# A change to a kernel

A Trainium2 kernel in Tile. Each change is traced through the code before it is run; then its result is given, and at the end why.

## The reference

~~~python
import jax, jax.numpy as jnp
from jax import lax
import numpy as np
D_MODEL = 1024
BATCH = 1
SEQ = 1024
DEPTH = 1
HEAD_DIM = 64
HEADS_PER_GROUP = 4
DILATED_GROUPS = ((128, 1), (512, 4), (2048, 16))
N_GROUPS = len(DILATED_GROUPS)
N_ATTN_HEADS = N_GROUPS * HEADS_PER_GROUP
ATTN_WIDTH = N_ATTN_HEADS * HEAD_DIM
ATTN_OUT_WIDTH = HEADS_PER_GROUP * HEAD_DIM
ROT_DIM = HEAD_DIM // 4
ROPE_THETA = 500000.0
BLOCK = 128
POOL_WINDOWS = (2, 4, 8, 16)
POOL_GROUP_WIDTH = 128
POOL_WIDTH = len(POOL_WINDOWS) * POOL_GROUP_WIDTH
N_BRANCHES = 2
IN_WIDTH = 3 * ATTN_WIDTH + POOL_WIDTH + N_BRANCHES * D_MODEL
D_FF = 2816
RMS_EPS = 1e-6
kernel_name = "hybrid_dilated_attn_pool_macaron_block"
def rms_norm(x, g):
    xf = x.astype(jnp.float32)
    y = xf * lax.rsqrt(jnp.mean(xf * xf, axis=-1, keepdims=True) + RMS_EPS)
    return (y * g.astype(jnp.float32)).astype(x.dtype)
def swiglu(x, w1, w3, w2):
    return (jax.nn.silu(x @ w1) * (x @ w3)) @ w2
def rope_tables(seq):
    pos = jnp.arange(seq, dtype=jnp.float32)
    inv = ROPE_THETA ** (-jnp.arange(0, ROT_DIM, 2, dtype=jnp.float32) / ROT_DIM)
    ang = pos[:, None] * inv[None, :]
    return jnp.cos(ang), jnp.sin(ang)
def apply_partial_rope(x, cos, sin):
    xf = x.astype(jnp.float32)
    half = ROT_DIM // 2
    x1, x2 = xf[..., :half], xf[..., half:ROT_DIM]
    c, s = cos[None, :, None, :], sin[None, :, None, :]
    out = jnp.concatenate([x1 * c - x2 * s, x2 * c + x1 * s, xf[..., ROT_DIM:]], axis=-1)
    return out.astype(x.dtype)
def dilated_window_attention(q, k, v, window, dilation):
    B, S, H, Dh = q.shape
    r = dilation
    L = S // r
    n_back = window // r
    nb = -(-L // BLOCK)
    Lp = nb * BLOCK
    def to_blocks(t):
        t = t.reshape(B, L, r, H, Dh).transpose(0, 2, 1, 3, 4)
        t = jnp.pad(t, ((0, 0), (0, 0), (0, Lp - L), (0, 0), (0, 0)))
        return t.reshape(B, r, nb, BLOCK, H, Dh)
    def band(t):
        prev = jnp.pad(t[:, :, :-1], ((0, 0), (0, 0), (1, 0), (0, 0), (0, 0), (0, 0)))
        return jnp.concatenate([prev, t], axis=3)
    qb = to_blocks(q)
    kk = band(to_blocks(k))
    vv = band(to_blocks(v))
    s = jnp.einsum('brnqhd,brnkhd->brnhqk', qb, kk).astype(jnp.float32) * (Dh ** -0.5)
    qi = jnp.arange(BLOCK)[:, None]
    kj = jnp.arange(2 * BLOCK)[None, :]
    dist = qi + BLOCK - kj
    key_pos = (jnp.arange(nb)[:, None, None] - 1) * BLOCK + kj[None]
    allowed = (dist >= 0)[None] & (dist <= n_back)[None] & (key_pos >= 0)
    s = jnp.where(allowed[None, None, :, None], s, -jnp.inf)
    m = jnp.max(s, axis=-1, keepdims=True)
    p = jnp.exp(s - m)
    l = jnp.sum(p, axis=-1, keepdims=True)
    o = jnp.einsum('brnhqk,brnkhd->brnqhd', p, vv.astype(jnp.float32)) / jnp.swapaxes(l, 3, 4)
    lse = (m + jnp.log(l))[..., 0]
    o = o.reshape(B, r, Lp, H, Dh)[:, :, :L].transpose(0, 2, 1, 3, 4).reshape(B, S, H, Dh)
    lse = lse.transpose(0, 1, 2, 4, 3).reshape(B, r, Lp, H)[:, :, :L].transpose(0, 2, 1, 3).reshape(B, S, H)
    return o, lse
def dilated_mixture_attention(q, k, v):
    B, S = q.shape[:2]
    cos, sin = rope_tables(S)
    q = apply_partial_rope(q, cos, sin)
    k = apply_partial_rope(k, cos, sin)
    outs, lses = [], []
    for g, (window, dilation) in enumerate(DILATED_GROUPS):
        hs = slice(g * HEADS_PER_GROUP, (g + 1) * HEADS_PER_GROUP)
        o, lse = dilated_window_attention(q[:, :, hs], k[:, :, hs], v[:, :, hs], window, dilation)
        outs.append(o)
        lses.append(lse)
    alpha = jax.nn.softmax(jnp.stack(lses, axis=0), axis=0)
    o = jnp.sum(alpha[..., None] * jnp.stack(outs, axis=0), axis=0)
    return o.reshape(B, S, ATTN_OUT_WIDTH).astype(v.dtype)
def multiscale_pool(p, w_pool, pool_scale):
    B, S, C = p.shape
    pf = p.astype(jnp.float32)
    cs0 = jnp.concatenate([jnp.zeros((B, 1, C), jnp.float32), jnp.cumsum(pf, axis=1)], axis=1)
    outs = []
    for gi, win in enumerate(POOL_WINDOWS):
        cs = slice(gi * POOL_GROUP_WIDTH, (gi + 1) * POOL_GROUP_WIDTH)
        c = cs0[..., cs]
        lagged = jnp.pad(c[:, :S - win + 1], ((0, 0), (win - 1, 0), (0, 0)))
        cnt = jnp.minimum(jnp.arange(1, S + 1), win).astype(jnp.float32)[None, :, None]
        outs.append((c[:, 1:] - lagged) / cnt - pf[..., cs])
    d = jnp.stack(outs, axis=2).astype(p.dtype)
    y = jnp.einsum('bsgc,gcd->bsgd', d, w_pool).reshape(B, S, C)
    return y * pool_scale
def setup_inputs(seed: int = 0) -> dict:
    key = jax.random.key(seed)
    ks = jax.random.split(key, 20)
    f32 = jnp.float32
    def nrm(k, shape, fan_in):
        return jax.random.normal(k, shape, f32) * (fan_in ** -0.5)
    def gain(k, shape):
        return 1.0 + 0.02 * jax.random.normal(k, shape, f32)
    L = DEPTH
    return {
        "x": jax.random.normal(ks[0], (BATCH, SEQ, D_MODEL), f32),
        "ffn1_norm": gain(ks[1], (L, D_MODEL)),
        "ffn1_w1": nrm(ks[2], (L, D_MODEL, D_FF), D_MODEL),
        "ffn1_w3": nrm(ks[3], (L, D_MODEL, D_FF), D_MODEL),
        "ffn1_w2": nrm(ks[4], (L, D_FF, D_MODEL), D_FF),
        "mix_norm": gain(ks[5], (L, D_MODEL)),
        "w_in": nrm(ks[6], (L, D_MODEL, IN_WIDTH), D_MODEL),
        "w_branch_attn": nrm(ks[7], (L, ATTN_OUT_WIDTH, D_MODEL), ATTN_OUT_WIDTH),
        "w_branch_pool": nrm(ks[8], (L, POOL_WIDTH, D_MODEL), POOL_WIDTH),
        "pool_w": nrm(ks[9], (L, len(POOL_WINDOWS), POOL_GROUP_WIDTH, POOL_GROUP_WIDTH), POOL_GROUP_WIDTH),
        "pool_scale": gain(ks[10], (L, POOL_WIDTH)),
        "w_out": nrm(ks[11], (L, D_MODEL, D_MODEL), D_MODEL),
        "ffn2_norm": gain(ks[12], (L, D_MODEL)),
        "ffn2_w1": nrm(ks[13], (L, D_MODEL, D_FF), D_MODEL),
        "ffn2_w3": nrm(ks[14], (L, D_MODEL, D_FF), D_MODEL),
        "ffn2_w2": nrm(ks[15], (L, D_FF, D_MODEL), D_FF),
        "final_norm": gain(ks[16], (D_MODEL,)),
    }
def reference(x, ffn1_norm, ffn1_w1, ffn1_w3, ffn1_w2, mix_norm, w_in, w_branch_attn, w_branch_pool,
              pool_w, pool_scale, w_out, ffn2_norm, ffn2_w1, ffn2_w3, ffn2_w2, final_norm):
    B, S, D = x.shape
    h = x
    for l in range(DEPTH):
        h = h + 0.5 * swiglu(rms_norm(h, ffn1_norm[l]), ffn1_w1[l], ffn1_w3[l], ffn1_w2[l])
        u = rms_norm(h, mix_norm[l])
        proj = u @ w_in[l]
        o = 0
        q = proj[..., o:o + ATTN_WIDTH].reshape(B, S, N_ATTN_HEADS, HEAD_DIM); o += ATTN_WIDTH
        k = proj[..., o:o + ATTN_WIDTH].reshape(B, S, N_ATTN_HEADS, HEAD_DIM); o += ATTN_WIDTH
        v = proj[..., o:o + ATTN_WIDTH].reshape(B, S, N_ATTN_HEADS, HEAD_DIM); o += ATTN_WIDTH
        pz = proj[..., o:o + POOL_WIDTH]; o += POOL_WIDTH
        gates = jax.nn.sigmoid(proj[..., o:o + N_BRANCHES * D_MODEL].reshape(B, S, N_BRANCHES, D_MODEL))
        y_attn = dilated_mixture_attention(q, k, v) @ w_branch_attn[l]
        y_pool = multiscale_pool(pz, pool_w[l], pool_scale[l]) @ w_branch_pool[l]
        merged = gates[:, :, 0] * y_attn + gates[:, :, 1] * y_pool
        h = h + merged @ w_out[l]
        h = h + 0.5 * swiglu(rms_norm(h, ffn2_norm[l]), ffn2_w1[l], ffn2_w3[l], ffn2_w2[l])
    return rms_norm(h, final_norm)
_drawn_inputs = setup_inputs
def setup_inputs(seed=0):
    import zlib
    import numpy as np
    out = dict(_drawn_inputs(seed))
    spreads = {}
    factors = {'ffn1_norm': 6.117,
     'mix_norm': 5.766,
     'pool_scale': 17.093,
     'ffn2_norm': 24.269,
     'final_norm': 8.19}
    for name, (base, spread) in spreads.items():
        noise = np.random.default_rng([zlib.crc32(name.encode()), seed]).standard_normal(out[name].shape)
        drawn = base * np.exp(spread * noise) if base else spread * noise
        out[name] = __import__('jax').numpy.asarray(drawn.astype(out[name].dtype))
    for name, factor in factors.items():
        out[name] = (out[name] * factor).astype(out[name].dtype)
    return out
~~~

## The kernel

This version passes the check below. Parts that the changes do not touch are left out, as marked.

~~~python
import math
from contextlib import ExitStack
import numpy as np
import concourse.bass as bass
import concourse.tile as tile
from concourse import mybir
from concourse._compat import with_exitstack
F32 = mybir.dt.float32
F32R = mybir.dt.float32r
AF = mybir.ActivationFunctionType
OP = mybir.AluOpType
AX = mybir.AxisListType
P = 128
S = 1024
D = 1024
NT = S // P
KT = D // P
# ... lines 18 to 20 left out
HALF = 512
HD = 64
# ... lines 23 to 36 left out
class Stream:
    def __init__(self, nc, pool):
        self.nc, self.pool = nc, pool
        self.pieces, self.tiles = [], {}
        self.depth = self.n_loaded = self.n_used = self.n_back = self.end = 0
    def load(self):
        while self.n_loaded < min(self.end, self.n_back + self.depth):
            j = self.n_loaded
            src, shape, *place = self.pieces[j]
            t = self.pool.tile([P, 1024], F32, tag="raw", bufs=RAW_BUFS, name=f"raw{j}") if not place else place[0](f"raw{j}")
            n = math.prod(shape)
            v = t[:, :n]
            if len(shape) == 2:
                v = v.rearrange("p (a c) -> p a c", a=shape[0])
            if len(shape) == 3:
                a = v.rearrange("p (a k c) -> p a k c", a=shape[0], k=shape[1])
                for k in range(shape[1]):
                    self.nc.sync.dma_start(a[:, :, k], src[:, :, k])
            else:
                self.nc.sync.dma_start(v, src)
            self.tiles[j] = v
            self.n_loaded += 1
    def get(self):
        j = self.n_used
        self.n_used += 1
        return self.tiles.pop(j)
    def back(self, n=1):
        self.n_back += n
        self.load()
NPAIR = NFT // 2
PAIRS = [slice(j, min(j + 2, NPAIR)) for j in range(0, NPAIR, 2)]
# ... lines 68 to 70 left out
DOWN = [
    Product(2, ((0, 1), (1, 1), OP.subtract), [(0, 1), (1, 1)], [(0, 1)], [((0, 1), 1), ((1, 1), 1)]),
    Product(4, ((1, 1),), [], [], [((0, 0), -1), ((0, 1), 1)]),
    Product(0, ((0, 0), (1, 1), OP.add), [(0, 0)], [(1, 1)], [((0, 0), 1), ((1, 1), 1)]),
    Product(3, ((1, 0), (0, 0), OP.subtract), [(1, 0)], [(0, 0)], [((0, 0), 1), ((1, 0), 1)]),
# ... lines 76 to 86 left out
def three(hi_lo_l, hi_lo_r):
    lh, ll = hi_lo_l
    rh, rl = hi_lo_r
    return ((lh, rh), (lh, rl), (ll, rh))
# ... lines 91 to 119 left out
):
    nc = tc.nc
    ve, ac, gp, pe = nc.vector, nc.scalar, nc.gpsimd, nc.tensor
# ... lines 123 to 129 left out
    def bank(tag, name):
        return psum.tile([P, HALF], F32, tag=tag, name=name)
# ... lines 132 to 150 left out
    raws = Stream(nc, keep)
    def ffn_pieces(w1, w3, w2, ahead):
# ... lines 153 to 155 left out
        raws.pieces += [(w[2 * j + i], (1024,), *spare(j, i)) for j, w, i in order]
        by = w2.rearrange("(j o p) c -> o p j c", o=2, p=P)
        for m in DOWN:
            for js in PAIRS:
                for k, n in m.loads:
                    raws.pieces.append((by[k][:, js, n * HALF:(n + 1) * HALF], (js.stop - js.start, HALF)))
# ... lines 162 to 173 left out
    def w_o_block(kn, s):
        k, n = kn
        return w_o_by[k][:, 2 * s:2 * s + 2, n * HALF:(n + 1) * HALF], (2, HALF)
    LATE = [([(pool_w, (512,))], None, 512)] + [([(w_ab[d], (768,))], None, 768) for d in range(KT)]
    late_o = {}
    for m, pr in enumerate(DOWN):
        for s in range(2):
            if m > 0 and len(pr.right) > 1:
                late_o[m, s] = len(LATE)
                LATE.append(([w_o_block(kn, s) for kn in pr.right[:2]], pr.right[2], 1024))
    late_w = [dram.tile([P, 2, late[2]], F32, name=f"late_w{i}") for i, late in enumerate(LATE)]
    ffn_pieces(w1a, w3a, w2a, 3)
    blocks_of = [mix_blocks(*m) for m in MIX]
    raws.pieces += [b[0] for b in blocks_of[:AHEAD]]
    for q, b in enumerate(blocks_of):
        raws.pieces += b[1:] if q < AHEAD else b
        if q < len(LATE):
            raws.pieces += LATE[q][0]
    raws.end = len(raws.pieces)
    ffn_pieces(w1b, w3b, w2b, 2)
    inv = {}
    def squares(t, out):
        inv[t] = small.tile([P, 2], F32, tag="nst", name=f"nst_{t}")
        ac.activation(out, h[t], AF.Square, accum_out=inv[t][:, 0:1])
    def inverse(t):
        st = inv[t]
        ve.tensor_scalar(st[:, 0:1], st[:, 0:1], 1.0 / D, EPS, op0=OP.mult, op1=OP.add)
        gp.tensor_tensor(st[:, 1:2], st[:, 0:1], mhalf, op=OP.pow)
    def scaled(t, out, gain):
        ve.scalar_tensor_tensor(out, h[t], inv.pop(t)[:, 1:2], gain, op0=OP.mult, op1=OP.mult)
    def scaled_part(t, c, gain):
        ve.scalar_tensor_tensor(h[t][:, c], h[t][:, c], inv[t][:, 1:2], gain[:, c], op0=OP.mult, op1=OP.mult)
    def norm_rows(t, gain, name, alloc=row):
        y = alloc(f"hn_{name}{t}")
        squares(t, y)
        inverse(t)
        scaled(t, y, gain)
        return y
    SUMS = ("t4", "b22", "b11", "t2", "b21", "t3", "t1")
    LOWS, HIGHS = slice(0, HALF), slice(HALF, S)
    def sums_of_x(pool, name, order, **kw):
        return {
            s: tuple(pool.tile([P, 4, HALF], F32R, name=f"x{part}_{s}_{name}", **kw) for part in ("hi", "lo"))
            for s in order
        }
    class Sevens:
        def __init__(self, name, X, fw, fs=None):
            self.name, self.X, self.fw, self.fs = name, X, fw, fs or fw
# ... lines 222 to 241 stand in the diff
            self.sv, self.n = sv, n
            self.a = []
            self.bank, self.w = {}, {}
# ... lines 245 to 251 stand in the diff
            a21, a22 = self.a[2:] or (None, None)
            n, half_tile = self.n, self.sv.half_tile
            if m == 1:
                src = a11
            elif m == 2:
                src = a12
            elif m == 4:
                src = a22
            elif m == 6:
                self.s1 = half_tile("s", f"{n}1")
                ve.tensor_tensor(self.s1, a21, a22, op=OP.add)
                self.s2 = half_tile("s", f"{n}2")
                ve.tensor_tensor(self.s2, self.s1, a11, op=OP.subtract)
                src = self.s2
            elif m == 7:
                src = half_tile("s", f"{n}3")
                ve.tensor_tensor(src, a11, a21, op=OP.subtract)
            elif m == 5:
                src = self.s1
# ... lines 271 to 277 stand in the diff
            w, n = self.w.pop(m), self.n
            x = {1: "b11", 2: "b21", 3: "b22", 4: "t4", 5: "t1", 6: "t2", 7: "t3"}[m]
            key = {1: "x", 2: "x", 5: "v", 3: "v"}.get(m, m)
            if m not in (2, 3):
                self.bank[key] = bank("mm" if key in ("x", "v") else "acc", f"u_{self.sv.name}{n}{m}")
            self.sv.product(self.bank[key], w, x, start=m not in (2, 3))
            if m == 3 and back:
                raws.back(2)
            return self.bank[key]
    class Rows:
        def __init__(self, X, what, src, t, tag="acc"):
            q = t % 4
            self.hi, self.lo = (v[:, :, q * P:(q + 1) * P] for v in X[what])
            p = bank(tag, f"x_{what}_{t}")
            self.p = p.rearrange("p (k q) -> p k q", k=4)
            for k in range(4):
                pe.transpose(self.p[:, k, :], src[:, k * P:(k + 1) * P], ident)
            ac.activation(self.hi, self.p, AF.Copy)
        def lower(self):
            ve.tensor_tensor(self.lo, self.p, self.hi.bitcast(F32), op=OP.subtract)
# ... lines 298 to 307 stand in the diff
            self.banks[i] = self.todo[i][0].run(self.todo[i][1])
        def run(self, high, after, first=0):
            X = self.sv.X
            y = high(4, 1)
            for t in range(4, NT):
                i = first + 2 * (t - 4)
                k = i + 1
                self.product(i)
                if t + 1 < NT:
                    high(t + 1, 0)
                lo = self.low[t - 4]
                b11, b21, b12, b22 = lo[:, LOWS], lo[:, HIGHS], y[:, LOWS], y[:, HIGHS]
                s = Rows(X, "b22", b22, t)
                t1, t3 = b11, b21
                t2, t4 = (self.sv.half_tile("s", f"{n}_{t}") for n in ("t2", "t4"))
                ve.tensor_tensor(t1, b12, b11, op=OP.subtract)
                ve.tensor_tensor(t2, b22, t1, op=OP.subtract)
                ve.tensor_tensor(t4, t2, b21, op=OP.subtract)
                gp.tensor_tensor(t3, b22, b12, op=OP.subtract)
                s.lower()
                self.operand(i + 2)
                self.out(i)
                self.product(k)
                self.operand(k + 2)
                rs = [Rows(X, what, src, t) for what, src in (("t1", t1), ("t2", t2), ("t4", t4), ("t3", t3))]
                if t + 1 < NT:
                    y = high(t + 1, 1)
                for r in rs:
                    r.lower()
                self.out(k)
                after(t)
                if t >= NT - 2:
                    self.more(t - NT + 2)
    class Pair:
        def __init__(self, sv, j, sums, early=False, spare=False):
            self.sv, self.j, self.sums = sv, j, sums
            self.place_of = [h_tile if spare else tmp, h_tile if early else tmp]
            self.u2 = (lambda n: h_tile(f"u2_{n}")[:, :HALF]) if spare else (lambda n: sv.half_tile("u", n))
            self.y = []
            self.A, self.B = Quad(sv, f"{j}a"), Quad(sv, f"{j}b")
            self.u = {}
        def place(self, row, cols):
            while len(self.y) <= row:
                self.y.append(self.place_of[len(self.y)](f"y_{self.sv.name}{self.j}_{len(self.y)}"))
# ... lines 352 to 356 left out
        def a_out(self, m, p):
            lows, highs = slice(0, HALF), slice(HALF, S)
# ... lines 359 to 378 left out
        def b_out(self, m, p):
            lows, highs = slice(0, HALF), slice(HALF, S)
# ... lines 381 to 389 left out
            elif m == 7:
                u[3] = self.sv.half_tile("u", f"{j}3")
                ve.tensor_tensor(u[3], p, u[2], op=OP.add)
            elif m == 5:
                c = self.sv.half_tile("u", f"{j}4")
# ... lines 395 to 408 left out
        def parts(self, place=None):
            j, y = self.j, self.y
            lows, highs = slice(0, HALF), slice(HALF, S)
# ... lines 412 to 414 left out
            both = (place or row)(f"gb_{self.sv.name}{j}")
# ... lines 416 to 421 left out
            ve.tensor_tensor(a21, a21, a11, op=OP.subtract)
            spill(5, a21)
            yield
            ve.tensor_tensor(a12, a12, a22, op=OP.subtract)
            spill(6, a12)
            yield
            e = both[:, lows] if place else self.sv.half_tile("u", f"{j}5")
            ve.tensor_tensor(e, a11, a22, op=OP.add)
            spill(0, e)
    def up(sv, sums, between, name, room, begun):
        with tc.manual_schedule():
            last = ORDER[-1]
            items = [(q, w, m, out) for q in begun for w, out in ((q.A, q.a_out), (q.B, q.b_out))
                     for m in ORDER if m not in (1, 2)]
            then = Pair(sv, len(begun), sums)
            ahead = [(w, m) for _, w, m, _ in items] + [(then.A, m) for m in ORDER[:2]]
            parts, res = [], []
            for k, (q, w, m, out) in enumerate(items):
                ahead[k + 2][0].operand(ahead[k + 2][1])
                res.append(w.run(m))
                if m == last:
                    raws.depth = 6 if q is not begun[-1] else 4
                if k > 0:
# ... lines 445 to 448 left out
                    if p is not q:
                        parts.append(p.parts())
# ... lines 451 to 455 left out
            begun[-1].finish()
        for j in range(len(begun), NPAIR - 1):
            q, then = then or Pair(sv, j, sums), None
# ... lines 459 to 464 left out
            if j == NPAIR - 2:
                end = Pair(sv, NPAIR - 1, sums)
                for m in ORDER[:2]:
                    end.A.operand(m)
# ... lines 469 to 471 left out
        d = Down(name, sums, sv.half_tile, end)
        with tc.manual_schedule():
# ... lines 474 to 476 left out
            for k, (w, m, out) in enumerate(items):
                if k + 2 < n:
                    items[k + 2][0].operand(items[k + 2][1])
                if k == 7:
                    d.load(0, tmp)
                    d.load(1, row)
                if k == n - 4:
                    d.sums_w(0)
                if k == n - 2:
                    raws.back(2)
                    d.sums_w(1)
                res.append(w.run(m, k < n - 1))
                if k == n - 1:
                    d.dp = room()
                    d.load(2)
                    d.begin(0)
                if k > 0:
                    items[k - 1][2](items[k - 1][1], res[k - 1])
            d.begin(1)
            end.b_out(ORDER[-1], res[-1])
        return d
    def spilled(name):
        return [
            [dram.tile([P, js.stop - js.start, HALF], F32, name=f"gs_{name}{m}_{js.start}") for js in PAIRS]
            for m in range(7)
        ]
    class Down:
        def __init__(self, name, sums, half_tile, pair):
# ... lines 505 to 507 left out
            self.held, self.g, self.ops, self.banks = {}, {}, {}, {}
# ... lines 509 to 515 left out
        def load(self, i, alloc=None):
            alloc = alloc or (tmp if i > 3 else lambda n: self.dp.tile([P, 1024], F32, tag="g", bufs=2, name=n))
            m, s = self.steps[i]
            g = alloc(f"g_{self.name}{i}").rearrange("p (a c) -> p a c", a=2)[:, :self.size(i)]
            nc.sync.dma_start(g, self.sums[DOWN[m].left][s])
            self.g[i] = g
        def split(self, side, srcs, n):
            hi, lo = (
                self.dp.tile([P, 2, HALF], F32R, tag=f"{side}{part}", bufs=3, name=f"{side}{part}_{self.name}{n}")
                for part in ("hi", "lo")
            )
            self.n_lo += 1
            whole = len(srcs) == 1 and srcs[0].shape[1] > 1
            eng = gp if self.n_lo % 4 == 0 else ve
            at = 0
            for src in srcs:
                n = src.shape[1]
                c = slice(at, at + n)
                ac.activation(hi[:, c], src, AF.Copy)
                for q in range(n if eng is gp else 1):
                    o = slice(q, q + 1) if eng is gp else slice(0, n)
                    d = slice(at + o.start, at + o.stop)
                    eng.tensor_tensor(lo[:, d], src[:, o], hi[:, d].bitcast(F32), op=OP.subtract)
                at += n
            return hi, lo
        def sums_w(self, i):
            m, s = self.steps[i]
            pr = DOWN[m]
            for kn in pr.loads:
                self.held[kn, s] = raws.get()
# ... lines 546 to 550 left out
            for a in range(self.size(i)):
                t = self.half_tile("s", f"w{i}_{a}").rearrange("p (a c) -> p a c", a=1)
                ve.tensor_tensor(t, self.held[x, s][:, a:a + 1], self.held[y, s][:, a:a + 1], op=op)
                self.right[i].append(t)
        def begin(self, i):
            m, s = self.steps[i]
            if i not in self.right:
                self.sums_w(i)
            w = self.split("b", self.right.pop(i), i)
            for kn in DOWN[m].drops:
                del self.held[kn, s]
            raws.back(len(DOWN[m].drops))
            self.ops[i] = (self.split("a", [self.g.pop(i)], i), w)
        def multiply(self, i, t):
            m, s = self.steps[i]
            if m not in self.banks:
                self.banks[m] = [bank(("mm", "acc")[m % 2], f"d_{self.name}{m}_{q}") for q in range(4)]
            (a, w), size = self.ops[i], self.size(i)
            ts = slice(t * P, (t + 1) * P)
            for j in range(size):
                first, last = s == 0 and j == 0, s == len(PAIRS) - 1 and j == size - 1
                for q, (l, r) in enumerate(three(tuple(v[:, j, ts] for v in a), tuple(v[:, j, :] for v in w))):
                    pe.matmul(self.banks[m][t], l, r, start=(first and q == 0), stop=(last and q == 2))
        def add(self, m, t):
            for (th, n), sign in DOWN[m].to:
                hs = h[4 * th + t][:, n * HALF:(n + 1) * HALF]
                ve.scalar_tensor_tensor(hs, self.banks[m][t], 0.5 * sign, hs, op0=OP.mult, op1=OP.add)
        def run(self, pool, after, tick=None):
            def half_tile(tag, n):
                return pool.tile([P, HALF], F32, tag=tag, bufs=4, name=f"{tag}_{self.name}{n}")
# ... lines 581 to 583 left out
            for i, (m, s) in enumerate(self.steps):
# ... lines 585 to 593 left out
                if done:
                    self.add(*done[0])
                    after(*done.pop(0))
                if s == len(PAIRS) - 1:
                    done = [(m, t) for t in range(4)]
                self.ops.pop(i - 1, None)
                if m == len(DOWN) - 1 and tick is None:
                    raws.depth = max(3, len(PAIRS) + 1 - s)
                if i == 1:
                    for _ in self.parts:
                        pass
                if i + 3 < n:
                    self.load(i + 3)
                if i + 2 < n:
                    self.begin(i + 2)
                if i == 0:
                    next(self.parts)
                if tick is not None:
                    tick(i)
    gain1 = consts.tile([P, KT], F32, name="gain1")
    warm = consts.tile([P, 1], F32, name="warm")
    cnt = consts.tile([P, 4, 16], F32, name="cnt")
    psc = consts.tile([P, 4], F32, name="psc")
    nc.scalar.dma_start(gain1, ffn1_norm)
    ac.activation(warm, mhalf, AF.Silu)
    scope = ExitStack()
    X = sums_of_x(scope.enter_context(sbuf("x1")), "f1", SUMS)
    for t in range(NT):
        h.append(h_tile(f"x{t}"))
    def load_rows(*ts):
        for t in ts:
            nc.sync.dma_start(h[t], x[t * P:(t + 1) * P, :])
    gain_row = keep.tile([P, D], F32, tag="gain", bufs=1, name="gain_ffn1")
    square = row("square")
    columns_tile = tmp("columns")
# ... lines 629 to 635 stand in the diff
        raws.depth = 3
        raws.load()
        load_rows(5)
        raws.depth = 4
        raws.load()
        load_rows(6, 7)
        raws.depth = 6
        raws.load()
    def pre_run(sv, todo, first, low):
        return Entry(sv, [(*((q.A, m, q.a_out), (q.B, m, q.b_out))[k],) for q, m in todo for k in range(2)], low,
                     lambda n: first.A.operand((6, 7)[n]))
    def begin_up1():
        load_all()
        idle = bank("mm", "idle")
        def keep_on(n):
            for _ in range(n):
                pe.matmul(idle[:, :P], ones, ones, start=True, stop=True)
        def widen(b):
            k = slice(4 * b, 4 * b + 4)
            ve.tensor_copy(columns[:, k], gain1[:, k, None].to_broadcast([P, 4, P]))
        def gains(b):
            p = bank("acc", f"gain{b}")
            for k in range(4):
                pe.transpose(p[:, k * P:(k + 1) * P], columns[:, 4 * b + k], ident)
            return p
        r = {}
        def rows(t, what, c):
            scaled_part(t, c, gain_row)
            r[t] = Rows(X, what, h[t][:, c], t)
        keep_on(12)
        widen(0)
        squares(0, square)
        widen(1)
# ... lines 669 to 705 stand in the diff
        inverse(4)
        r[0].lower()
        for t in (2, 3):
            rows(t, "b21", HIGHS)
            r[t - 1].lower()
        entry.product(2)
        entry.out(1)
        squares(5, square2)
        r[3].lower()
        entry.product(3)
        entry.operand(4)
        entry.out(2)
        entry.operand(5)
        entry.out(3)
        def high(t, part):
            if part == 0:
                inverse(t)
                return
            scaled(t, h[t], gain_row)
            return h[t]
        def after(t):
            if t + 2 < NT:
                squares(t + 2, square2)
            if t == 5:
                raws.depth = 8
                raws.load()
        entry.run(high, after, 4)
        return pairs
    sums = spilled("f1")
    mstack, dstack, left_b = ExitStack(), ExitStack(), ExitStack()
    X_mix = {}
    def down_room(name):
        return dstack.enter_context(sbuf(f"down_{name}"))
    def room1():
        scope.close()
        X_mix.update(sums_of_x(left_b.enter_context(sbuf("xa")), "mix", ("b21", "b11")))
        return down_room("f1")
    def load_residual():
# ... lines 744 to 746 left out
        gains_of.append(load_gain(mix_norm, "mix"))
# ... lines 748 to 751 left out
    with sbuf("up1", "right") as fp:
        sv1 = Sevens("f1", X, fp)
        with tc.manual_schedule():
            begun = begin_up1()
        down = up(sv1, sums, load_residual, "f1", room1, begun)
    raws.depth = RAW_BUFS
    qk_dram = [dram.tile([2, 2, HD, S], F32, name=f"qk{u}") for u in range(HPAIRS * GROUPS)]
    table_dram = [dram.tile([P, 2, HALF], F32, name=f"table{g}") for g in range(GROUPS)]
# ... lines 760 to 762 left out
    def by_tiles(g, v, half):
# ... lines 764 to 767 left out
        return v[:, half * HALF:(half + 1) * HALF]
# ... lines 769 to 774 left out
    class Mix:
        def __init__(self, sv, q):
            self.kind, self.g, self.hp = MIX[q]
            self.q = q
            self.quad = Quad(sv, f"m{q}")
            self.order = self.g if self.kind in ("qk", "v") else 0
            self.y, self.then = [], None
        def place(self, row_, half):
            while len(self.y) <= row_:
                n = f"y_m{self.q}_{len(self.y)}"
                early = self.q < 2 and not self.y
                self.y.append(fm.tile([P, S], F32, tag="y", bufs=2, name=n) if early else h_tile(n))
            return by_tiles(self.order, self.y[row_], half)
        def out(self, m, p):
# ... lines 789 to 799 left out
            else:
# ... lines 801 to 809 left out
                if gate:
                    self.then = c
        def activate(self):
            if self.then is not None:
                ac.activation(self.then, self.then, AF.Sigmoid)
                self.then = None
        def finish(self):
            return {"qk": self.rotate, "v": self.turn, "pool": self.window, "gate": self.store}[self.kind]()
        def store(self):
            yield 3
            if self.q == len(MIX) - 1:
                last_gate.append((gate_dram[self.g], self.y))
# ... lines 822 to 825 left out
        def rotate(self):
# ... lines 827 to 833 left out
            rows = qk_dram[u].rearrange("a h d (t c) -> t (a h) d c", t=2)[:, :, :16]
            ro = tmp(f"ro{u}").rearrange("p (a c) -> p a c", a=2)
            for t in range(2):
                nc.scalar.dma_start(ro[t * HD:(t + 1) * HD, 0, :], rows[t])
# ... lines 838 to 840 left out
            gp.tensor_tensor(ro[:, 1, :], ro[:, 1, :], tab[:, 1, :], op=OP.mult)
# ... lines 842 to 845 left out
            for t in range(2):
                nc.scalar.dma_start(rows[t], ro[t * HD:(t + 1) * HD, 0, :])
            if self.hp == 1 and g + 1 < GROUPS:
                load_table(g + 1)
        def turn(self):
            yield 1
            for hp in range(HPAIRS):
                u = hp * GROUPS + self.g
                parts = [keep.tile([P, S], F32R, tag="h", bufs=NT, name=f"v{u}_{part}") for part in range(2)]
                for b in range(2):
                    p = bank("acc", f"tv{u}_{b}")
# ... lines 857 to 859 left out
                    hi, lo = (v[:, b * HALF:(b + 1) * HALF] for v in parts)
                    ac.activation(hi, p, AF.Copy)
                    ve.tensor_tensor(lo, p, hi.bitcast(F32), op=OP.subtract)
                    yield 1
                yield 1
                for part, v in enumerate(parts):
                    nc.sync.dma_start(v_dram[u][:, part], v.bitcast(F32))
        def window(self):
            yield 1
            for a in range(2):
# ... lines 870 to 884 left out
                ve.scalar_tensor_tensor(src[:, w:], src[:, w:], 1.0 / w, y[:, w:], op0=OP.mult, op1=OP.subtract)
                ve.tensor_tensor(src[:, :w], st[:, :w], y[:, :w], op=OP.subtract)
                yield 1
                hi, lo = part_tile(f"pd{g}_hi"), part_tile(f"pd{g}_lo")
                for c in (LOWS, HIGHS):
                    ac.activation(hi[:, c], src[:, c], AF.Copy)
                    ve.tensor_tensor(lo[:, c], src[:, c], hi[:, c].bitcast(F32), op=OP.subtract)
# ... lines 892 to 894 left out
                for c in (LOWS, HIGHS):
                    p = bank("acc", f"pm{g}_{len(ps)}")
                    for q, (l, r) in enumerate(three(w_parts, (hi[:, c], lo[:, c]))):
                        pe.matmul(p, l, r, start=(q == 0), stop=(q == 2))
                    ps.append(p)
                    ac.activation(hi[:, c], p, AF.Identity, scale=psc[:, g:g + 1])
                    ve.scalar_tensor_tensor(lo[:, c], p, psc[:, g:g + 1], hi[:, c].bitcast(F32),
                                            op0=OP.mult, op1=OP.subtract)
                    yield 1
                yield 1
                for part, v in enumerate((hi, lo)):
                    nc.sync.dma_start(pool_dram[g][:, part], v.bitcast(F32))
    last_gate = []
    pool_w_in = []
    def load_pool_w():
        pool_w_in.append(fm.tile([P, 2, HALF], F32R, tag="y", bufs=2, name="pool_w"))
        nc.sync.dma_start(pool_w_in[0].bitcast(F32), late_w[0])
    tables = {}
    def load_table(g):
        tables[g] = keep.tile([P, 2, HALF], F32, tag="gain", bufs=1, name=f"table{g}_in")
        nc.sync.dma_start(tables[g], table_dram[g])
    def split_late(i):
        pieces, op, n = LATE[i]
        flat = [raws.get() for _ in pieces]
# ... lines 919 to 921 left out
        if op is None:
            hi = keep.tile([P, 1024], F32R, tag="tmp", bufs=TMP_BUFS, name=f"late_hi{i}")[:, :n]
        else:
            hi = flat[1].bitcast(F32R)
            for c in (LOWS, HIGHS):
                ve.tensor_tensor(w[:, c], w[:, c], flat[1][:, c], op=op)
                yield 1
        lo = w.bitcast(F32R)
        for c in range(0, n, HALF):
            c = slice(c, min(c + HALF, n))
            ac.activation(hi[:, c], w[:, c], AF.Copy)
            gp.tensor_tensor(lo[:, c], w[:, c], hi[:, c].bitcast(F32), op=OP.subtract)
            yield 1
        yield 1
        for part, v in enumerate((hi, lo)):
            nc.sync.dma_start(late_w[i][:, part], v.bitcast(F32))
        raws.back(len(pieces))
    ring = {}
    def load_ring(u, tile):
        ring[u] = []
        for a in range(2):
            y, hi = tile(F32, f"qk{u}_{a}_in"), tile(F32R, f"qk{u}_{a}_hi")
            nc.sync.dma_start(y, qk_dram[u][a].rearrange("h d c -> (h d) c"))
            ring[u].append((hi, y.bitcast(F32R), y))
    def split_ring(u, n):
        hi, lo, y = ring[u][n // 2]
        c = (LOWS, HIGHS)[n % 2]
        ac.activation(hi[:, c], y[:, c], AF.Copy)
        gp.tensor_tensor(lo[:, c], y[:, c], hi[:, c].bitcast(F32), op=OP.subtract)
# ... lines 951 to 961 left out
    def load_values(u, tile=part_tile):
        v_of[u] = [tile(f"v{u}_{part}_in") for part in range(2)]
        for part, v in enumerate(v_of[u]):
            nc.sync.dma_start(v.bitcast(F32), v_dram[u][:, part])
# ... lines 966 to 971 left out
    y_pool = [X_mix[what][n].rearrange("p a c -> p (a c)").rearrange("p (q c) -> p q c", q=2)
              for what in ("b21", "b11") for n in range(2)]
# ... lines 974 to 980 left out
    def mix_operand(k):
        if k < len(items):
            q, m = items[k]
            if q == len(mixes):
                mixes.append(Mix(svm, q))
            mixes[q].quad.operand(m, None if k > 1 else gp)
    entry = Entry(svm, [(q.quad, m, q.out) for j in (0, 2) for m in (1, 2) for q in mixes[j:j + 2]], h[:4],
                  mix_operand)
    with sbuf("steps1", "right") as pool:
# ... lines 990 to 993 left out
        def load_rope():
            given.append(own_row("rope")[:, :768].rearrange("p (i c) -> p i c", i=GROUPS * NT))
            nc.sync.dma_start(given[0], c_rope)
        def widen(g):
            wide[g] = own_row(f"wide{g}").rearrange("p (s j t a c) -> p s j t a c", s=2, j=4, t=2, a=4)
            for s in range(2):
                for t in range(2):
                    src = given[0][:, g * NT + 4 * t:g * NT + 4 * t + 4, None, 16 * s:16 * s + 16]
                    gp.tensor_copy(wide[g][:, s, :, t], src.to_broadcast([P, 4, 4, 16]))
        def make_table(g, tag):
            tab = own_row(f"table{g}").rearrange("p (s c) -> p s c", s=2)
            for s in range(2):
                p = bank(tag, f"table{g}_{s}")
# ... lines 1007 to 1011 left out
        def rows_first(t, tag):
            rs = [Rows(X_mix, "b11", h[t][:, LOWS], t, tag), Rows(X_mix, "b21", h[t][:, HIGHS], t, tag)]
            for r in rs:
                r.lower()
        def after1(m, t):
            if m == len(DOWN) - 3:
                nc.sync.dma_start(h_dram[0][t], h[t])
                squares(t, own_row(f"square{t}"))
            elif m == len(DOWN) - 1:
                nc.sync.dma_start(h_dram[0][4 + t], h[4 + t])
                if t < 3:
                    rows_y[4 + t] = tmp(f"hn_mix{4 + t}")
                    squares(4 + t, rows_y[4 + t])
                if 0 < t < 3:
                    inverse(3 + t)
        def scale_in_place(t):
            scaled(t, h[t], gains_of[0])
        tasks = {
            4: [(load_rope,), (load_small,)],
            9: [(widen, 0)],
            10: [(make_table, 0, "mm")],
# ... lines 1033 to 1035 left out
            22: [(make_table, 2, "mm")],
            31: [(inverse, 0)],
            32: [(inverse, 1), (scale_in_place, 0)],
            33: [(inverse, 2), (scale_in_place, 1), (rows_first, 0, "mm")],
            34: [(inverse, 3), (scale_in_place, 2), (rows_first, 1, "mm")],
            35: [(scale_in_place, 3), (rows_first, 2, "mm")],
            37: [(rows_first, 3, "acc")],
            39: [(entry.operand, 0), (entry.operand, 1)],
# ... lines 1044 to 1047 left out
        raws.load()
# ... lines 1049 to 1052 left out
    def high_mix(t, part):
        if part == 0:
            if t > 5:
                inverse(t)
# ... lines 1057 to 1059 left out
    def after_mix(t):
        if t == 4:
            rows_y[7] = tmp("hn_mix7")
            squares(7, rows_y[7])
    with tc.manual_schedule():
        entry.run(high_mix, after_mix)
        later, results = [], {}
        load_table(0)
        for k in range(len(items) + 4):
            if k - 1 in results and items[k - 1][1] == 1:
                mixes[items[k - 1][0]].out(1, results.pop(k - 1))
# ... lines 1071 to 1073 left out
            if k < len(items):
                q, m = items[k]
                results[k] = mixes[q].quad.run(m)
                if m == 7 and q < len(LATE):
                    later.append([k + 1, split_late(q)])
            if k - 1 in results:
                q, m = items[k - 1]
                mixes[q].out(m, results.pop(k - 1))
                if m == 3:
                    later.append([k, mixes[q].finish()])
# ... lines 1084 to 1095 left out
            if k == len(items) - 12:
                later.append([k, first_ring()])
# ... lines 1098 to 1115 left out
    def open_w_o():
        wo_pools.append(wo.enter_context(sbuf(f"wo{len(wo_pools)}", "right")))
    def w_o_tile(i):
        w_o_parts[i] = wo_pools[i // 2 % 2].tile([P, 2, 2, HALF], F32R, tag="wo", bufs=2, name=f"w_o{i}")
# ... lines 1120 to 1127 left out
    def first_w_o():
        x, y, how = DOWN[0].right
        for st in range(2):
            a, b = (load_block(kn, st, tmp, f"w_o_in{st}_{n}") for n, kn in enumerate((x, y)))
# ... lines 1132 to 1134 left out
            for q in range(2):
                gp.tensor_tensor(a[:, q], a[:, q], b[:, q], op=how)
                yield
            yield
            for q in range(2):
                ac.activation(w[:, 0, q], a[:, q], AF.Copy)
                gp.tensor_tensor(w[:, 1, q], a[:, q], w[:, 0, q].bitcast(F32), op=OP.subtract)
# ... lines 1142 to 1145 left out
    def split_whole(i, eng):
        w, src = w_o_tile(i), w_o_in.pop(i)
        ac.activation(w[:, 0], src, AF.Copy)
        for q in range(2 if eng is gp else 1):
            c = slice(q, q + 1) if eng is gp else slice(0, 2)
            eng.tensor_tensor(w[:, 1, c], src[:, c], w[:, 0, c].bitcast(F32), op=OP.subtract)
# ... lines 1152 to 1175 left out
    def make_factors(hp, eng):
# ... lines 1177 to 1184 left out
        eng.tensor_tensor(w, top.to_broadcast(every), m, op=OP.subtract)
# ... lines 1186 to 1188 left out
        eng.tensor_tensor(f, w, l, op=OP.mult)
        eng.tensor_tensor(top[:, 0], f[:, 0], f[:, 1], op=OP.add)
        eng.tensor_tensor(top[:, 0], top[:, 0], f[:, 2], op=OP.add)
        ve.reciprocal(top, top)
        eng.tensor_tensor(f, w, top.to_broadcast(every), op=OP.mult)
        f_of[hp] = sums_o.tile([P, GROUPS, NT * 2, HD], F32, tag="f", bufs=1, name=f"f_of{hp}")
        for g in range(GROUPS):
            src = f[:, g].rearrange("p i a -> p (i a)")[:, :, None].to_broadcast([P, NT * 2, HD])
            if hp == 0:
                gp.tensor_copy(f_of[hp][:, g], src)
# ... lines 1199 to 1203 left out
    def factor_rows(hp, g, half):
        p = bank("mm", f"fa{hp}_{g}_{half}")
# ... lines 1206 to 1210 left out
    def blocks(g, i):
        return 1 if tokens(g, i)[2] is None else 2
    T = {}
    def scores(s):
# ... lines 1215 to 1217 left out
        ks = slice((i + 1 - n) * P, (i + 1) * P)
        ps = [bank("mm", f"s{s}_{a}")[:, :n * P] for a in range(2)]
        (qhi, qlo, _), (khi, klo, _) = ring[u]
        for j, (l, r) in enumerate(three((qhi, qlo), (khi, klo))):
            for a in range(2):
                rows = slice(a * HD, (a + 1) * HD)
                pe.matmul(ps[a], l[rows, i * P:(i + 1) * P], r[rows, ks], start=(j == 0), stop=(j == 2))
        T[s] = {"s": ps}
    def masked(s):
# ... lines 1227 to 1230 left out
        p = d.pop("s")
# ... lines 1232 to 1243 left out
    def exponents(s):
        hp, g, i = slots[s]
        d = T[s]
        st, e = d.pop("st"), d["e"]
# ... lines 1248 to 1256 left out
    def trans_p(q):
        tiles, n = pair(q)
        banks = [bank("acc", f"tp{q}_{j}") for j in range(-(-n // HALF))]
        tp[q] = []
        for s, c0, w in tiles:
            p = banks[c0 // HALF][:, c0 % HALF:c0 % HALF + w] if n <= HALF else banks[s % 2][:, :w]
            e = T[s].pop("e").rearrange("p a c -> p (a c)")
            for j in range(w // P):
                pe.transpose(p[:, j * P:(j + 1) * P], e[:, j * P:(j + 1) * P], ident)
            tp[q].append((p, c0, w))
        if n <= HALF:
            tp[q] = [(banks[0][:, :n], 0, n)]
    def split_p(q):
        tiles, n = pair(q)
        hi = a2.tile([P, 2 * HALF], F32R, tag="ehi", name=f"ehi{q}")
        lo = a2.tile([P, 2 * HALF], F32R, tag="elo", name=f"elo{q}")
        todo = tp.pop(q)
        for p, c0, w in todo:
# ... lines 1275 to 1310 left out
    def combine(hp, half, adds, lower):
# ... lines 1312 to 1320 left out
        hi, lo = (v[:, c] for v in att_parts[hp])
        ac.activation(hi, o[2], AF.Copy)
        lower.tensor_tensor(lo, o[2], hi.bitcast(F32), op=OP.subtract)
# ... lines 1324 to 1326 left out
    def branch(n):
# ... lines 1328 to 1331 left out
        todo = [
# ... lines 1333 to 1379 left out
    def merge(k):
# ... lines 1381 to 1384 left out
        todo = [
# ... lines 1386 to 1421 left out
    first = first_w_o()
# ... lines 1423 to 1520 left out
    ops, banks = {}, {}
# ... lines 1522 to 1534 left out
        ops[i] = tuple(op.tile([P, 2, HALF], F32R, tag=f"a{part}", bufs=3, name=f"o_{part}{i}") for part in ("hi", "lo"))
        ac.activation(ops[i][0], lefts[i], AF.Copy)
    def lo_o(i):
        hi, lo = ops[i]
        ve.tensor_tensor(lo, lefts.pop(i), hi.bitcast(F32), op=OP.subtract)
# ... lines 1540 to 1569 left out
    def lower(rs):
        for r in rs:
            r.lower()
# ... lines 1573 to 1630 left out
        raws.end = len(raws.pieces)
        raws.depth = 4
# ... lines 1633 to 1662 left out
        raws.depth = 5
# ... lines 1664 to 1677 left out
    raws.depth = 6
# ... lines 1679 to 1686 left out
    raws.depth = RAW_BUFS
# ... lines 1688 to 1690 left out
    def after2(m, t):
# ... lines 1692 to 1695 left out
        rows = slice(t * P, (t + 1) * P)
# ... lines 1697 to 1742 left out
def _layout(i):
# ... lines 1744 to 1756 left out
    for hp in range(HPAIRS):
        for g in range(GROUPS):
            c = (4 * g + 2 * hp) * HD
            cols = np.concatenate([w[:, b + c:b + c + P] for b in (0, 768, 1536)], axis=1)
            rows = cols.reshape(KT, P, 384).transpose(1, 0, 2).reshape(P, 4, 768)
# ... lines 1762 to 1777 left out
def kernel(**inputs):
# ... lines 1779 to 1783 left out
    for name in _ORDER:
        v = np.ascontiguousarray(given[name])
        arrays[f"in_{name}_dram"] = v
        args.append(nc.dram_tensor(f"in_{name}_dram", v.shape, mybir.dt.from_np(v.dtype), kind="ExternalInput").ap())
    args.append(nc.dram_tensor("out_0_dram", (S, D), F32, kind="ExternalOutput").ap())
# ... lines 1789 to 1792 left out
~~~

## The check

Each version is built for the chip and then run in the instruction-level simulator with its race detector on. The run must end, and the outputs must be finite and agree with the reference within bounds. A version can fail by a data race, a semaphore race, a deadlock, NaN or inf, wrong values, a read of memory that it has not written, or a refusal by the build. The simulator fills memory that was never written with NaN and refuses most reads of bytes that still belong to an earlier tile. Tile gives a tile its slot at its first write; tiles of one tag take their slots in the order in which the code first writes them, while other ready work may be reordered; a deadlock over slots is found when the kernel is built.

## Change 1, to the kernel above

~~~diff
--- before.py
+++ after.py
@@ -222,20 +222,27 @@
             self.n_lo = 0
         def half_tile(self, tag, n):
             return self.fs.tile([P, HALF], F32, tag=tag, bufs=4, name=f"{tag}_{self.name}{n}")
-        def split(self, src, n, eng=None):
+        def split(self, src, n, eng=None, then=None):
             w = self.fw.tile([P, 2, HALF], F32R, tag="wc", bufs=4, name=f"wc_{self.name}{n}")
             ac.activation(w[:, 0], src, AF.Copy)
             self.n_lo += 1
             eng = eng or (ve if self.n_lo % 3 == 0 else gp)
-            eng.tensor_tensor(w[:, 1], src, w[:, 0].bitcast(F32), op=OP.subtract)
+            def lower():
+                eng.tensor_tensor(w[:, 1], src, w[:, 0].bitcast(F32), op=OP.subtract)
+            if then is None:
+                lower()
+            else:
+                then.append(lower)
             return w
         def product(self, p, w, x, start=True):
-            hi, lo = self.X[x]
             for k in range(4):
-                r = slice(k * P, (k + 1) * P)
-                for q, (a, b) in enumerate(three((w[:, 0, r], w[:, 1, r]), (hi[:, k, :], lo[:, k, :]))):
-                    pe.matmul(p, a, b, start=(start and k == 0 and q == 0), stop=(k == 3 and q == 2),
-                              skip_group_check=not start)
+                self.terms(p, w, x, k, range(3), start)
+        def terms(self, p, w, x, k, which, start=True, c=slice(0, HALF)):
+            (hi, lo), r = self.X[x], slice(k * P, (k + 1) * P)
+            all_of = three((w[:, 0, r], w[:, 1, r]), (hi[:, k, c], lo[:, k, c]))
+            for q in which:
+                pe.matmul(p[:, c], *all_of[q], start=(start and k == 0 and q == 0 and not c.start), stop=(k == 3 and q == 2),
+                          skip_group_check=not start or c != slice(0, HALF))
     ORDER = (1, 6, 2, 7, 5, 4, 3)
     class Quad:
         def __init__(self, sv, n):
@@ -245,7 +252,7 @@
         def get(self):
             r = raws.get()
             self.a += [r[:, :HALF], r[:, HALF:]]
-        def operand(self, m, eng=None):
+        def operand(self, m, eng=None, then=None):
             if not self.a or (m not in (1, 2) and len(self.a) == 2):
                 self.get()
             a11, a12 = self.a[:2]
@@ -271,7 +278,10 @@
             else:
                 src = half_tile("s", f"{n}4")
                 ve.tensor_tensor(src, a12, self.s2, op=OP.subtract)
-            self.w[m] = self.sv.split(src, f"{n}{m}", eng)
+            self.w[m] = self.sv.split(src, f"{n}{m}", eng, then)
+        def begin(self):
+            self.bank["x"] = bank("mm", f"u_{self.sv.name}{self.n}1")
+            return self.bank["x"], self.w.pop(1)
         def run(self, m, back=True):
             if m not in self.w:
                 self.operand(m)
@@ -298,10 +308,16 @@
     class Entry:
         def __init__(self, sv, todo, low, more):
             self.sv, self.todo, self.low, self.more = sv, todo, low, more
-            self.banks = {}
-        def operand(self, i):
+            self.banks, self.begun = {}, {}
+        def operand(self, i, then=None):
             if i < len(self.todo):
-                self.todo[i][0].operand(self.todo[i][1], gp)
+                self.todo[i][0].operand(self.todo[i][1], gp, then)
+        def part(self, i, c, which):
+            if i not in self.banks:
+                self.begun[i] = self.todo[i][0].begin()
+                self.banks[i] = self.begun[i][0]
+            for k in range(4):
+                self.sv.terms(*self.begun[i], "b11", k, which, c=c)
         def out(self, i):
             self.todo[i][2](self.todo[i][1], self.banks.pop(i))
         def product(self, i):
@@ -629,7 +645,10 @@
     columns = columns_tile.rearrange("p (k c) -> p k c", k=KT)
     def load_all():
         nc.scalar.dma_start(ident, c_ident)
-        load_rows(0, 1, 2, 3)
+        load_rows(0, 1)
+        raws.depth = 1
+        raws.load()
+        load_rows(2, 3)
         raws.depth = 2
         raws.load()
         load_rows(4)
@@ -669,37 +688,43 @@
         inverse(0)
         g = [gains(b) for b in range(2)]
         keep_on(2)
-        ve.tensor_copy(gain_row[:, LOWS], g[0])
-        squares(1, square)
-        squares(2, square)
-        rows(0, "b11", LOWS)
-        inverse(1)
-        keep_on(2)
-        inverse(2)
-        squares(3, square)
-        rows(1, "b11", LOWS)
-        r[0].lower()
-        keep_on(3)
-        rows(2, "b11", LOWS)
-        inverse(3)
-        r[1].lower()
-        keep_on(3)
         pairs = [Pair(sv1, j, sums, True, j == 2) for j in range(3)]
         entry = pre_run(sv1, [(q, m) for m in (1, 2) for q in pairs[:2]] + [(pairs[2], m) for m in (1, 2)],
                         pairs[0], h[:4])
-        entry.operand(0)
+        lowers = []
+        first, second = slice(0, 2 * P), slice(2 * P, HALF)
+        ve.tensor_copy(gain_row[:, LOWS], g[0])
+        squares(1, square)
+        inverse(1)
+        entry.operand(0, lowers)
+        lowers.pop()()
+        squares(2, square)
+        rows(0, "b11", LOWS)
+        keep_on(2)
+        rows(1, "b11", LOWS)
+        inverse(2)
+        keep_on(3)
+        for t in (0, 1):
+            r[t].lower()
+        squares(3, square)
+        entry.part(0, first, (0, 2))
+        entry.part(0, first, (1,))
+        entry.operand(1, lowers)
+        rows(2, "b11", LOWS)
+        inverse(3)
+        lowers.pop()()
+        r[2].lower()
+        entry.part(1, first, (0, 1))
         rows(3, "b11", LOWS)
-        r[2].lower()
-        keep_on(2)
+        entry.part(1, first, (2,))
         r[3].lower()
         ve.tensor_copy(gain_row[:, HIGHS], g[1])
-        entry.product(0)
-        entry.operand(1)
+        entry.part(0, second, range(3))
         square2 = columns_tile
         squares(4, square2)
         for t in (0, 1):
             rows(t, "b21", HIGHS)
-        entry.product(1)
+        entry.part(1, second, range(3))
         entry.out(0)
         entry.operand(2)
         entry.operand(3)
~~~

### Trace

1. The diff, hunk by hunk.
 - `split` gains `then`: the `lower` closure writes `w[:, 1]` of a "wc" tile, at once or later.
 - `product` now calls the new `terms`, which multiplies a column range `c` with chosen terms `which`.
 - `Quad.operand` passes `then` on; the new `begin` takes an "mm" bank as `bank["x"]` and pops `w[1]`.
 - `Entry` gains `begun`, a `then` argument and `part`.
 - `load_all` loads rows 0 and 1, one raw piece, rows 2 and 3, then depth 2 as before.
 - `begin_up1` is reordered. Products 0 and 1 become two column halves, 0:256 and 256:512, of their banks.

2. Does `terms` keep old products unchanged? With the default `c`, `p[:, 0:512]` is the whole bank, `hi[:, k, c]` is the old operand, and `not c.start` is `not 0`, so True. `start` is again `start and k == 0 and q == 0`. `skip_group_check` is `not start or False`. The order is k outer and q inner. Twelve identical matmuls result.

3. Does half-bank accumulation give the right sums? `part(0, first, (0, 2))` issues k=0 q=0 with `start` True on columns 0:256. The Trainium skill's PSUM page says such a matmul clears the written bits of the whole 2 KiB bank in the quadrants written, and M is 128, so all four quadrants. Columns 0:256 are overwritten and their bits set; columns 256:512 have clear bits. The k=0 q=2 matmul adds, then k=1 to 3 add q=0 and q=2, making 8 matmuls. `part(0, first, (1,))` adds 4 with `start` False. Each of the 12 terms occurs once.

4. What does the second half do? `part(0, second, range(3))` has `c.start` = 256, so `start` is False throughout. Its k=0 q=0 meets clear bits and overwrites; the other 11 add. A set start here would have cleared the first half's bits before the later m=2 product accumulates, but the code avoids it. Does anything set bits of 256:512 in between? The intervening PE work is transposes into "acc" tiles, and `part(1, ...)` in another "mm" tile. Two live tiles do not share a bank, so the bits remain clear.

5. The same for index 1: terms (0, 1), then (2,), then all three on the second half. The first matmul has q=0 and `start` True. All 12 terms per half occur once. `stop` falls early for index 0, at k=3 q=2 before the q=1 terms; the PSUM page states that `last_mm` has no observable effect, and `c != slice(0, HALF)` sets `skip_group_check`.

6. Are the X columns written before each read? `Rows` writes `q * P:(q + 1) * P` in each k, so t=0 and 1 fill 0:256 and t=2 and 3 fill 256:512. In the new order `rows(0)` and `rows(1)` precede, both `lower()` calls run in `for t in (0, 1)`, then the first parts come. `r[2].lower()` and `r[3].lower()` both precede `part(0, second, ...)` and `part(1, second, ...)`. `part` hard-codes "b11", which is the mapping of m=1; `todo` entries 0 and 1 are `(pairs[0].A, 1)` and `(pairs[0].B, 1)`, so this is right.

7. Are the weights complete? `entry.operand(0, lowers)` writes the high part and appends `lower`; `lowers.pop()()` follows directly, long before term q=2 reads `w[:, 1]`. For operand 1 the pop comes after `inverse(3)` and before `part(1, first, (0, 1))`. The list never holds two. The closure binds `eng`, `w` and `src` of its own call, and `eng` is assigned before any call. GpSimd subtracts SBUF from SBUF, which is legal.

8. Is the weight data loaded? `load_all()` runs first; at depth 1 `load` issues piece 0, and depths 2 to 6 follow. `get` for pieces 0 and 1 finds both entries. Moving piece 0 before rows 2 and 3 changes only queue order of disjoint destinations.

9. Do norms and in-place scaling still follow each other? `squares(t)` reads all of `h[t]`, and `rows(t)` later overwrites its low half. The sequence is squares 1, inverse 1, squares 2, rows 0, rows 1, inverse 2, squares 3, rows 2, inverse 3, rows 3. Each t has squares, inverse, rows in order, with 0 done earlier. `gain_row[:, LOWS]` is written before `rows(0)`. `squares(4, square2)` still follows the gain transposes that read the columns tile.

10. Can slots deadlock under `manual_schedule`? "acc" first writes run gain0, gain1, r0, r1, r2, r3. The g[0] copy precedes r0; r0 and r1 are lowered before r2. `gain1` stays open until after r3, so at most gain1, r2 and r3 are live then, fewer than the old order demanded with r0 to r2. Its size is not printed. "mm" runs idle, u0, u1, then product 2; the last `keep_on(3)` precedes u0, so idle is released sooner than before. "wc" has 4 slots: operands 0 to 3 fill them, and operand 4 needs operand 0's slot, whose last reader is the second half of part 0, earlier in the code. No wait points forward.

11. Do later users of the state match? `part` sets `banks[0]` and `banks[1]`, so `out(0)` and `out(1)` pop them; `begin` sets `bank["x"]`, which m=2 needs. `begin` pops `w[1]` exactly once, since `part` tests `i not in self.banks`, and `out(0)` comes after the last part. Omitting `run(1)` omits no `raws.back`, as that happens only for m=3. `Pair.__init__` as printed creates no tile, so its earlier call writes nothing. Other `Entry.operand` callers leave `then` at None and get the immediate lower.

12. The riskiest access is the second-half accumulation with no start. It closes on the bank-wide clear made by the `not c.start` term in the first half, with no write to those columns between. Neither operand order nor slots show a fault. The forecast is a pass, with small doubt over unprinted pool sizes.

Verdict before the run: it passes the check (chance of passing: 91 in 100).

### Result

The version passed the check. It also gave the right result on a Trainium2 chip.

## Why change 1 passed

A near version gave wrong values:

~~~text
output 0 (1, 1024, 1024): relative error 1.704e-01 (under 2e-2 is asked for); farthest at (0, 209, 203): 9.591012954711914 for -6.347141742706299
~~~

From that version to this one:

~~~diff
--- before.py
+++ after.py
@@ -242,5 +242,5 @@
             all_of = three((w[:, 0, r], w[:, 1, r]), (hi[:, k, c], lo[:, k, c]))
             for q in which:
-                pe.matmul(p[:, c], *all_of[q], start=(start and k == 0 and q == 0), stop=(k == 3 and q == 2),
+                pe.matmul(p[:, c], *all_of[q], start=(start and k == 0 and q == 0 and not c.start), stop=(k == 3 and q == 2),
                           skip_group_check=not start or c != slice(0, HALF))
     ORDER = (1, 6, 2, 7, 5, 4, 3)
~~~

The easiest place to break is the shared bank. `part` fills it in two column halves, and m=2 later accumulates into the same `bank["x"]`, because `key` maps both 1 and 2 to "x" and m=2 passes `start=m not in (2, 3)`, which is False.

The PSUM page gives the deciding rule: a matmul with start set clears the written bits, not the data, over the whole 2 KiB bank in the quadrants it writes. `and not c.start` lets only the `first` half (columns 0:256) set start. The `second` half finds clear bits and overwrites, and sets its own bits. Both halves then have their bits set when m=2 arrives, and it adds.

Without that term, the second half's k=0 q=0 matmul clears the bits of columns 0:256 after their sums are complete. The data survives, so `entry.out(0)` still reads it, but the m=2 product then overwrites those columns and loses the m=1 sum. This affects pairs[0].A and pairs[0].B, entries 0 and 1. The near version's message is finite and wrong, 1.704e-01 against 2e-2, farthest at row 209. That row lies in tokens 0:256, the columns affected. The message names no bank, so the row is only a sign, but the two versions differ in this term alone.

The trace in hindsight. The forecast was right. Steps 3 and 4 decided it: they found the bank-wide clear, the single start, and the later m=2 accumulation that a second start would spoil.

Step 10 is loose in one place and false in another. "at most gain1, r2 and r3 are live then" holds as a bound, but it is not where the peak lies: `r[2].lower()` precedes `rows(3, "b11", LOWS)`, so the peak is gain1, r0 and r1, three banks. "fewer than the old order demanded with r0 to r2": the old order ran `r[0].lower()` before `rows(2, "b11", LOWS)`, so its peak was also gain1 plus two, three as well.

Steps 8 and 10 leaned on left-out lines, the order of the raw pieces and the pool sizes. The pass settles both doubts for this version.

To carry over. When one PSUM accumulation is split into column halves of a bank that a later product adds to, check that only the first matmul in that bank sets start, since on trn2 a start clears the written bits of the whole bank in the quadrants written.
